# A change to a kernel

A Trainium2 kernel in raw Bass. Each change is traced through the code before it is run; then its result is given, and at the end why.

## The inputs

From the reference program:

~~~python
D_MODEL = 1024
BATCH = 1
SEQ = 1024
DEPTH = 1
GDN_HEADS = 4
GDN_HEAD_DIM = 128
GDN_WIDTH = GDN_HEADS * GDN_HEAD_DIM
CONV_WIDTH = 4
CHUNK = 64
SWA_HEADS = 8
SWA_HEAD_DIM = 64
SWA_WIDTH = SWA_HEADS * SWA_HEAD_DIM
DILATED_PATTERNS = ((128, 1), (512, 4), (2048, 16))
NUM_BUCKETS = 32
MAX_DISTANCE = 2048
MIX_WIDTH = GDN_WIDTH + SWA_WIDTH
IN_SIZES = (GDN_WIDTH, GDN_WIDTH, GDN_WIDTH, GDN_WIDTH, GDN_HEADS, GDN_HEADS,
            SWA_WIDTH, SWA_WIDTH, SWA_WIDTH)
IN_COLS = sum(IN_SIZES)
D_FF = ((-(-8 * D_MODEL // 3)) + 255) // 256 * 256
RMS_EPS = 1e-6
DEPTH_2 = 2
GRID_W = 64
CTX_LEN = 256
HEAD_DIM = 64
RWKV_HEADS = 6
GQA_Q_HEADS = 6
GQA_KV_HEADS = 2
GQA_REP = GQA_Q_HEADS // GQA_KV_HEADS
NA_HEADS = 4
RWKV_W = RWKV_HEADS * HEAD_DIM
GQA_W = GQA_Q_HEADS * HEAD_DIM
GQA_KV_W = GQA_KV_HEADS * HEAD_DIM
NA_W = NA_HEADS * HEAD_DIM
D_MIX = RWKV_W + GQA_W + NA_W
DECAY_RANK = 32
ICLR_RANK = 32
D_IN = sum(_SPLIT_SIZES)
Q_BLOCK = 128
NA_WIN_ROWS = 8
def setup_inputs(seed=0):
    out = dict(first_inputs(seed))
    for name, value in second_inputs(seed + 1).items():
        if name != "x":
            out[name + "_2"] = value
    return out
def setup_inputs(seed=0):
    import zlib
    import numpy as np
    out = dict(_drawn_inputs(seed))
    spreads = {}
    factors = {'ctx_2': 8.0,
     'c_ctx_2': 5.988,
     'b_mod_2': 8.0,
     'decay_w2_2': 8.0,
     'iclr_a0_2': 3.223,
     'iclr_a2_2': 2.901,
     'rwkv_k_k_2': 28.338,
     'rwkv_k_a_2': 8.0,
     'rwkv_gn_g_2': 8.0,
     'rwkv_gn_b_2': 64.0,
     'gqa_q_norm_2': 8.0,
     'gqa_k_norm_2': 8.0,
     'na_rpb_2': 64.0,
     'ln_b_2': 4.155}
    for name, (base, spread) in spreads.items():
        noise = np.random.default_rng([zlib.crc32(name.encode()), seed]).standard_normal(out[name].shape)
        drawn = base * np.exp(spread * noise) if base else spread * noise
        out[name] = __import__('jax').numpy.asarray(drawn.astype(out[name].dtype))
    for name, factor in factors.items():
        out[name] = (out[name] * factor).astype(out[name].dtype)
    return out
~~~

## The kernel

This version passes the check below. Parts that the changes do not touch are left out, as marked.

~~~python
import numpy as np
from contextlib import ExitStack
import concourse.bass as bass
from concourse import mybir
F32 = mybir.dt.float32
ALU = mybir.AluOpType
ACT = mybir.ActivationFunctionType
AX_X = mybir.AxisListType.X
ds = bass.ds
P = 128
TOP = 53208
D = 1024
KT = D // P
SEQ = 1024
# ... lines 15 to 28 left out
BUCKETS, MAX_DISTANCE = 32, 2048
# ... lines 30 to 66 left out
def dilated_table():
    dist = SEQ - 1 - np.arange(GELEN)
    d = np.maximum(dist, 1).astype(np.float32)
    half = BUCKETS // 2
# ... lines 71 to 81 left out
        self.sem = ctx.enter_context(nc.semaphore(name))
        self.planned = start
class Steps:
    def __init__(self, signal, names, iterations, by=1):
        names = names.split() if isinstance(names, str) else names
        self.sem, self.base, self.by = signal.sem, signal.planned, by
        self.index = {name: i for i, name in enumerate(names)}
        assert len(self.index) == len(names)
        signal.planned += by * len(names) * iterations
    def at(self, it, name):
        return it * (self.by * len(self.index)) + (self.base + self.by * (self.index[name] + 1))
    def last(self, it, name):
        return it * (self.by * len(self.index)) + (self.base + self.by * (self.index[name] + 1 - len(self.index)))
    def before(self, it, n):
        return it * (self.by * len(self.index)) + (self.base + self.by * n)
class Core:
    def __init__(self, nc, ctx, io):
        self.nc, self.io = nc, io
        self.arena = ctx.enter_context(nc.sbuf_tensor("arena", [P, TOP], F32))
        self.psum = ctx.enter_context(nc.psum_tensor("psum", [P, 8, 512], F32))
# ... lines 102 to 108 left out
        self.moved = [Signal(nc, ctx, f"moved{i}") for i in range(24)]
# ... lines 110 to 133 left out
        self.psum = core.psum[:, bank0:8, :]
# ... lines 135 to 139 left out
        self.moved = [Signal(nc, ctx, f"{name}_moved{i}") for i in range(12)]
        self.stages = []
class Room:
    def __init__(self, *areas):
        self.areas = [list(a) for a in areas]
    def take(self, core, *shape):
        n = int(np.prod(shape))
        area = next(a for a in self.areas if a[0] + n <= a[1])
        area[0] += n
        return core.region(area[0] - n, *shape)
class Stage:
    steps = 0
# ... lines 152 to 179 left out
        for _ in main or ():
            pass
        for _ in side:
            pass
        for _ in second:
# ... lines 185 to 199 left out
class Gemm(Stage):
    def __init__(self, core, mats, pieces, segments, moving, splits, kind, unroll, out, stage=None):
        super().__init__(core)
        self.mats, self.pieces, self.moving, self.splits, self.kind = mats, pieces, moving, splits, kind
# ... lines 204 to 214 left out
    def plan(self, col, first, n):
        c, whole = self.c, max(n // self.U, 1)
        U = min(self.U, n)
# ... lines 218 to 257 left out
    def run_pe(self, pe):
        def body(L, it):
            g = 0
            for u in range(L["U"]):
                for s, (n0, n1) in enumerate(self.splits):
                    for m in range(len(self.mats)):
                        bank = g % 4
                        steps = L["act"] if g % 2 == 0 else L["dve"]
# ... lines 266 to 280 left out
        at = it * (L["U"] * self.tok) + ((L["first"] + u) * self.tok + n0)
# ... lines 282 to 293 left out
                                eng.wait_ge(self.c.moved[u].sem, it * 16 + L["moved"][u])
# ... lines 295 to 313 left out
    def run_pool(self, pool):
        if self.kind != "store":
            return
        def body(L, it):
            for u in range(L["U"]):
# ... lines 319 to 323 left out
                row = it * (L["U"] * P) + (L["first"] + u) * P
# ... lines 325 to 331 left out
class Proj(Stage):
    def __init__(self, core, w, tiles, moving, splits, out, ring, nring, eighth=(), silu=()):
        super().__init__(core)
        self.eighth, self.silu = eighth, silu
        self.w, self.tiles, self.moving, self.splits, self.out, self.ring, self.nring = w, tiles, moving, splits, out, ring, nring
# ... lines 337 to 340 left out
        self.s_pe = Steps(core.pe, names, 1)
        self.s_act = Steps(core.act, names, 1)
# ... lines 343 to 349 left out
        self.steps = len(names)
    def unit(self, i):
        return self.c.W[:, i % 4 * 1024:i % 4 * 1024 + 1024].rearrange("p (k f) -> p k f", k=KT)
    def wait_stored(self, eng, row):
        i = [r for _, r in self.tiles].index(row)
        eng.wait_ge(self.c.stored[i % self.nring].sem, self.out_base[i % self.nring] + 16 * (i // self.nring + 1))
    def sp(self, sp):
        E, A, last = self.s_pe, self.s_act, len(self.splits) - 1
        def load(i):
            col = self.tiles[i][0]
            sp.dma_start(self.unit(i), self.w[:, :, col:col + P]).then_inc(self.c.w_in[i % 4].sem, 16)
# ... lines 361 to 364 left out
        for i, (_, row) in enumerate(self.tiles):
# ... lines 366 to 369 left out
            sp.dma_start(self.out[row * P:(row + 1) * P, 0:self.tok],
                         self.ring[:, i % self.nring, :]).then_inc(self.c.stored[i % self.nring].sem, 16)
# ... lines 372 to 374 left out
        E, A = self.s_pe, self.s_act
# ... lines 376 to 387 left out
    def run_act(self, act):
        E, A = self.s_pe, self.s_act
        g = 0
        for i in range(len(self.tiles)):
            for s, (n0, n1) in enumerate(self.splits):
# ... lines 393 to 401 left out
                else:
                    act.copy(dst, src).then_inc(A.sem, 1)
# ... lines 404 to 406 left out
        for _ in range(self.steps):
# ... lines 408 to 410 left out
class TokenNorm(Stage):
# ... lines 412 to 419 left out
        self.s_pe = Steps(core.pe, [f"t{t}_{h}" for t in range(n) for h in range(2)], 1)
# ... lines 421 to 427 left out
        self.s_act, self.s_dve = Steps(core.act, act, 1), Steps(core.dve, dve, 1)
# ... lines 429 to 432 left out
        E, A, Dv = self.s_pe, self.s_act, self.s_dve
# ... lines 434 to 442 left out
    def half(self, t, h):
        return [(k, self.dst[:, k, t * P:(t + 1) * P], self.c.psum[:, 2 * (t % 2) + h, k % 4 * P:(k % 4 + 1) * P])
                for k in range(4 * h, 4 * h + 4)]
    def run_act(self, act):
        E, A, Dv = self.s_pe, self.s_act, self.s_dve
        for i in range(self.n + 2):
            if i < self.n:
                act.wait_ge(Dv.sem, Dv.at(0, f"ss{i}"))
                act.activation(self.st[:, i, 1:2], self.st[:, i, 0:1], ACT.Sqrt, scale=1.0 / D, bias=EPS).then_inc(A.sem, 1)
            if i > 1:
                act.wait_ge(E.sem, E.at(0, f"t{i - 2}_0"))
# ... lines 454 to 456 left out
    def run_dve(self, dve):
        E, A, Dv = self.s_pe, self.s_act, self.s_dve
        for i in range(self.n + 2):
            if i < self.n:
                x = self.rows[:, i, :]
                dve.wait_ge(self.sems[i].sem, self.base[i] + 16)
                if i > 1:
                    dve.wait_ge(E.sem, E.at(0, f"t{i - 2}_1"))
                dve.tensor_tensor_reduce(self.zs[:, i % 2, :], x, x, 1.0, 0.0, ALU.mult, ALU.add, self.st[:, i, 0:1])
                dve.drain().then_inc(Dv.sem, 1)
            if 0 < i <= self.n:
                t = i - 1
                dve.wait_ge(A.sem, A.at(0, f"sd{t}"))
# ... lines 470 to 472 left out
            if i > 1:
                dve.wait_ge(E.sem, E.at(0, f"t{i - 2}_1"))
# ... lines 475 to 478 left out
    def __init__(self, src, dst, at=None, scale=None, shift=None, gate=None):
        self.src, self.dst, self.at, self.scale, self.shift, self.gate = src, dst, at, scale, shift, gate
class TokenGemm(Stage):
    def __init__(self, core, room, w, lhs, tiles, kind, rows, dst=None, group=1, again=False, extra=(), after=()):
        super().__init__(core)
        self.w, self.lhs, self.tiles, self.kind, self.dst, self.group, self.again = w, lhs, tiles, kind, dst, group, again
        self.extra, self.after, self.row_src = extra, after, rows
        n, take = len(tiles), lambda *shape: room.take(core, *shape)
        self.K, self.n = len(w), n
# ... lines 488 to 493 stand in the diff
        lag = 2 if group == 1 else 1
        self.mid = [self.groups[g - lag] if self.turned and g >= lag else [] for g in range(len(self.groups))]
        self.end = [t for grp in self.groups[len(self.groups) - lag:] for t in grp] if self.turned else []
        if extra:
            self.mid[0] = [f"x{e}" for e in range(len(extra))]
        self.resident = self.K <= 8
        self.chunks = self.K * (1 if self.resident else len(self.groups))
# ... lines 501 to 512 left out
        for i, name in enumerate(rows):
# ... lines 514 to 516 left out
        for g, grp in enumerate(self.groups):
            half = self.K // 2
            turns = [f"t{t}_{h}" for t in self.mid[g] for h in range(2)]
# ... lines 520 to 527 stand in the diff
                dve += evs + [f"{x}{t}" for t in grp for x in ("y", "mu")] + [f"{x}{t}" for x in ("ss", "ri", "z") for t in grp]
        pe += [f"t{t}_{h}" for t in self.end for h in range(2)]
        act += [f"ev{t}" for t in self.end]
        dve += [f"ev{t}" for t in self.end]
        self.s_pe, self.s_act, self.s_dve = Steps(core.pe, pe, 1), Steps(core.act, act, 1), Steps(core.dve, dve, 1)
        for j in range(self.chunks):
            g, k = (len(self.groups) - 1, j) if self.resident else divmod(j, self.K)
# ... lines 535 to 539 left out
    def bank(self, t, h):
        return self.c.psum[:, 2 * (t % 2) + h, :]
# ... lines 542 to 544 left out
        before = sum(1 for e in range(len(self.extra)) if e == t % 2)
        return self.x_base[t % 2] + 16 * (before + t // 2 + 1)
    def wait_product(self, eng, t, g):
        E = self.s_pe
        eng.wait_ge(E.sem, E.at(0, f"u{g}_{self.K - 1}"))
        if t > 1:
            eng.wait_ge(self.c.moved[2 + t % 2].sem, self.z_base[t % 2] + 16 * (t // 2))
            if self.turned:
                eng.wait_ge(E.sem, E.at(0, f"t{t - 2}_1"))
    def sp(self, sp):
        E = self.s_pe
        for j in range(self.chunks):
# ... lines 557 to 566 left out
            sp.dma_start(self.chunk(j), self.w[j % self.K]).then_inc(self.c.w_in[j % 8].sem, 16)
    def run_pool(self, pool):
        c, E, Dv = self.c, self.s_pe, self.s_dve
# ... lines 570 to 573 left out
        def load(t):
            if t < 2 and t < len(self.extra):
                pool.wait_ge(E.sem, E.at(0, f"tx{t}_1"))
            pool.dma_start(self.x[:, t % 2, :], self.tiles[t].src).then_inc(c.moved[t % 2].sem, 16)
# ... lines 578 to 586 left out
    def run_pe(self, pe):
        ps, E, A, Dv = self.c.psum, self.s_pe, self.s_act, self.s_dve
        ident = self.c.const("ident")
        used = [None, None]
        def turn(t):
# ... lines 592 to 601 left out
            for h, st in ((0, A), (1, Dv)):
                if used[s] is not None:
                    pe.wait_ge(st.sem, st.at(0, f"ev{used[s]}"))
# ... lines 605 to 608 left out
            used[s] = t
        for g, grp in enumerate(self.groups):
            for k in range(self.K):
                j = k if self.resident else g * self.K + k
                if k == self.K // 2:
                    for t in self.mid[g]:
                        turn(t)
                if g == 0 or not self.resident:
# ... lines 617 to 623 stand in the diff
                ins.then_inc(E.sem, 1)
        for t in self.end:
            turn(t)
    def half(self, t, h):
        at, s = self.tile(t).at, self.slot(t)
        return [(k, self.dst[:, k, at:at + P], self.c.psum[:, 4 + 2 * s + h, k % 4 * P:(k % 4 + 1) * P])
                for k in range(4 * h, 4 * h + 4)]
    def run_act(self, act):
        E, A, Dv = self.s_pe, self.s_act, self.s_dve
        nm, ss, sd, nb = [lambda t, i=i: self.st[:, t % 2, i:i + 1] for i in range(4)]
        def out(t):
            x = self.tile(t)
            act.wait_ge(E.sem, E.at(0, f"t{t}_0"))
            for k, dst, src in self.half(t, 0):
# ... lines 638 to 640 left out
                    ins = act.activation(dst, src, ACT.Copy, scale=x.scale(k))
            ins.then_inc(A.sem, 1)
        for g, grp in enumerate(self.groups):
# ... lines 644 to 651 stand in the diff
                for name in ("ss", "ss2_") if self.again else ("ss",):
                    for t in grp:
                        act.wait_ge(Dv.sem, Dv.at(0, f"{name}{t}"))
                        act.activation(sd(t), ss(t), ACT.Sqrt, scale=1.0 / D, bias=EPS).then_inc(A.sem, 1)
                continue
            for t in grp:
                act.wait_ge(self.c.moved[t % 2].sem, self.x_landed(t))
                act.activation(self.x[:, t % 2, :], self.x[:, t % 2, :], ACT.Copy, scale=ALPHA).then_inc(A.sem, 1)
            for t in grp:
                act.wait_ge(Dv.sem, Dv.at(0, f"mu{t}"))
                act.activation(self.sq[:, t % 2, :], self.z[:, t % 2, :], ACT.Square, bias=nm(t)).then_inc(A.sem, 1)
            for t in grp:
                act.wait_ge(Dv.sem, Dv.at(0, f"ss{t}"))
                act.activation(sd(t), ss(t), ACT.Sqrt, scale=1.0 / D, bias=LN_EPS).then_inc(A.sem, 1)
            for t in grp:
                act.wait_ge(Dv.sem, Dv.at(0, f"ri{t}"))
                act.activation(self.sq[:, t % 2, :], self.z[:, t % 2, :], ACT.Identity, bias=nb(t), scale=sd(t)).then_inc(A.sem, 1)
        for t in self.end:
            out(t)
    def run_dve(self, dve):
        E, A, Dv = self.s_pe, self.s_act, self.s_dve
        nm, ss, sd, nb = [lambda t, i=i: self.st[:, t % 2, i:i + 1] for i in range(4)]
        HALF = (slice(0, 512), slice(512, D))
        loaded = set()
        def out(t):
            x = self.tile(t)
            dve.wait_ge(E.sem, E.at(0, f"t{t}_1"))
            for k, dst, src in self.half(t, 1):
                if x.shift:
                    ins = dve.tensor_scalar(dst, src, x.scale(k), x.shift(k), ALU.mult, ALU.add)
# ... lines 682 to 684 left out
        def row(name):
            if name not in loaded:
                dve.wait_ge(*self.row_end[name])
# ... lines 688 to 693 stand in the diff
                dve.tensor_tensor_reduce(z[:, HALF[0]], z[:, HALF[0]], z[:, HALF[1]], 1.0, 0.0, ALU.add, ALU.add, ss(t))
                dve.drain().then_inc(Dv.sem, 1)
            for t in grp:
                z = self.z[:, t % 2, :]
# ... lines 698 to 707 stand in the diff
            if not self.again:
                return
            for t in grp:
                z = self.z[:, t % 2, :]
                dve.tensor_tensor_reduce(self.sq[:, t % 2, :], z, z, 1.0, 0.0, ALU.mult, ALU.add, ss(t))
                dve.drain().then_inc(Dv.sem, 1)
            for t in grp:
                dve.wait_ge(A.sem, A.at(0, f"sd2_{t}"))
                dve.reciprocal(sd(t), sd(t))
                dve.drain()
                dve.tensor_scalar(self.sq[:, t % 2, :], self.z[:, t % 2, :], sd(t), None, ALU.mult).then_inc(Dv.sem, 1)
        def layer_norm(g, grp):
# ... lines 720 to 735 left out
            for t in grp:
                dve.wait_ge(A.sem, A.at(0, f"sd{t}"))
# ... lines 738 to 741 left out
            for t in grp:
# ... lines 743 to 746 left out
                dve.tensor_tensor(z, z, row("b"), ALU.add)
                dve.drain().then_inc(Dv.sem, 1)
        for g, grp in enumerate(self.groups):
            for t in self.mid[g]:
                out(t)
            (rms if self.kind == "rms" else layer_norm)(g, grp)
        for t in self.end:
            out(t)
class Modulation(Stage):
    def __init__(self, lane, room, cond, w, par, bias, ms, gates):
# ... lines 757 to 763 stand in the diff
        self.row_base = [lane.moved[2 + i].planned for i in range(2)]
        lane.moved[4].planned += 32
        self.bias_in = lane.moved[4].planned
        for l, i in self.pieces:
            for s in range(2):
                lane.moved[s].planned += 16
            for c in range(self.conds(l, i)) if i > 3 else ():
                lane.moved[2 + c].planned += 16
        self.row_end = [lane.moved[2 + i].planned for i in range(2)]
        self.steps = 4 * len(self.pieces) + 4
        self.names = [f"p{p}_{c}" for p, (l, i) in enumerate(self.pieces) for c in range(self.conds(l, i) if i > 3 else 1)]
        dve = []
# ... lines 776 to 784 stand in the diff
        return 1 if l == 1 and i > 3 else 2
    def events(self):
        for step in range(self.steps):
            p, s = divmod(step - 4, 4)
            yield (p, s // 2) if step >= 4 and f"p{p}_{s // 2}" in self.names and s % 2 else None
# ... lines 790 to 796 stand in the diff
            pool.dma_start(self.ring[:, half, :, :], src).then_inc(c.moved[half].sem, 16)
        for l in range(2):
# ... lines 799 to 828 stand in the diff
                pool.dma_start(self.gates[l][done[1]][:, 512 * (i - 4):512 * (i - 3)],
                               self.row[:, done[1], :]).then_inc(c.moved[2 + done[1]].sem, 16)
            yield
        for x in range(2):
            pool.wait_ge(c.moved[2 + x].sem, self.row_end[x])
    def run_pe(self, pe):
        ps, ones, Dv = self.c.psum[:, 0, :], self.c.const("ones"), self.s_dve
        last = None
        for done in self.events():
# ... lines 838 to 845 stand in the diff
                    ins = pe.matmul(ps[0:1, :], ones[:, 0:1], self.acc[:, 2 * (p % 2) + x, :], start=True, stop=True)
                else:
                    for c in range(2):
                        for f in range(4):
                            ins = pe.matmul(ps[:, 4 * c + f:4 * c + f + 1], self.acc[:, 2 * (p % 2) + c, f * P:(f + 1) * P],
# ... lines 851 to 854 left out
    def run_act(self, act):
        act.activation(self.sc, self.cond, ACT.Silu).then_inc(self.s_act.sem, 1)
        yield
    def run_dve(self, dve):
        ps, stores, E, Dv = self.c.psum[:, 0, :], [0, 0], self.s_pe, self.s_dve
        dve.wait_ge(self.s_act.sem, self.s_act.at(0, "silu"))
# ... lines 861 to 877 stand in the diff
            if done:
                p, x = done
                l, i = self.pieces[p]
# ... lines 881 to 895 left out
class GdnPrep(Stage):
# ... lines 897 to 906 left out
        self.s_pool = Steps(core.pool, "pads", 1)
        self.s_pe = Steps(core.pe, "sum0 sum1", GH)
        self.s_act = Steps(core.act, "silu0 sq0 silu1 sq1 silu2 std0 std1", GH)
        self.s_dve = Steps(core.dve, "conv0 conv1 conv2 out0 out1", GH)
        self.steps = 7 * GH
    def run_pool(self, pool):
        def load(h):
            for i in range(3):
                tile = h + i * GH
                self.gemm.wait_stored(pool, tile)
                pool.dma_start(self.raw[i][:, 3:], self.proj[tile * P:(tile + 1) * P, 0:SEQ]).then_inc(self.c.moved[i].sem, 16)
        for i in range(3):
            ins = pool.memset(self.raw[i][:, 0:3], 0.0)
        ins.then_inc(self.s_pool.sem, 1)
# ... lines 921 to 939 left out
    def run_act(self, act):
        A, E, Dv = self.s_act, self.s_pe, self.s_dve
        def silu(h, i):
# ... lines 943 to 945 left out
        def square(h, i):
            act.wait_ge(A.sem, A.at(h, f"silu{i}"))
            if h:
                act.wait_ge(Dv.sem, Dv.at(h - 1, f"out{i}"))
            act.activation(self.sq[i], self.cv[i], ACT.Square).then_inc(A.sem, 1)
# ... lines 951 to 965 left out
    def run_dve(self, dve):
        A, Dv = self.s_act, self.s_dve
# ... lines 968 to 987 left out
        dve.wait_ge(self.s_pool.sem, self.s_pool.at(0, "pads"))
# ... lines 989 to 1008 left out
        self.steps = 4
        self.s_pe = Steps(core.pe, "proj", 1)
        self.s_act = Steps(core.act, "beta expa abs exp ln", 1)
        self.s_dve = Steps(core.dve, "biased pos g", 1)
# ... lines 1013 to 1060 left out
class Gdn(Stage):
    RN = GN // 2
    def __init__(self, core, room, q, k, v, beta, g, out):
# ... lines 1064 to 1066 left out
        take = lambda *shape: room.take(core, *shape)
# ... lines 1068 to 1087 left out
        self.s_pe = Steps(core.pe, self.prod, 1)
# ... lines 1089 to 1095 left out
        self.s_act, self.s_dve, self.s_pool = Steps(core.act, act, 1), Steps(core.dve, dve, 1), Steps(core.pool, pool, 1)
# ... lines 1097 to 1117 left out
    def bank(self, p):
        return self.c.psum[:, self.place[p] % self.nb, :]
    def cols(self, a, c, h):
        return a[:, h * SEQ + c * P:h * SEQ + (c + 1) * P]
    def run_pool(self, pool):
        b, s, E, A, Dv = self.b, self.s_pool, self.s_pe, self.s_act, self.s_dve
        HALF = (slice(0, 64), slice(64, P))
# ... lines 1125 to 1172 left out
    def run_pe(self, pe):
        b, s, A, Dv, O = self.b, self.s_pe, self.s_act, self.s_dve, self.s_pool
        ident, up = self.c.const("ident"), self.c.const("upper")
        HALF = (slice(0, 64), slice(64, P))
# ... lines 1177 to 1231 left out
                four(out, lambda h: hh(f"wT{i}", h), lambda h: hh("S", h), False).then_inc(s.sem, 1)
# ... lines 1233 to 1301 left out
    def run_act(self, act):
        b, s, E, Dv, O = self.b, self.s_act, self.s_pe, self.s_dve, self.s_pool
        HALF = (slice(0, 64), slice(64, P))
        eight = lambda a: a.rearrange("p (i t) -> p i t", i=8)
        for r in range(-1, self.RN + 1):
            t, u = r % 2, (r + 1) % 2
            for name in self.order(r):
# ... lines 1309 to 1312 left out
                if p[:2] == "gr":
                    act.wait_ge(Dv.sem, Dv.at(0, f"dd{i}@{r}"))
                    D = b[f"D{i}{u}"]
# ... lines 1316 to 1354 left out
    def run_dve(self, dve):
        b, s, E, A, O = self.b, self.s_dve, self.s_pe, self.s_act, self.s_pool
# ... lines 1357 to 1360 left out
        for r in range(-1, self.RN + 1):
            t, u = r % 2, (r + 1) % 2
            for name in self.order(r):
                p, ps = name.split("@")[0], self.bank(name)
                i = p[-1]
                if p[:2] == "gr":
                    D, gcol = b[f"D{i}{u}"], b[f"gcol{i}{u}"]
# ... lines 1368 to 1422 left out
class GdnOut(Stage):
# ... lines 1424 to 1430 left out
        self.s_pe = Steps(core.pe, "sum", GH)
        self.s_act = Steps(core.act, "sq std", GH)
        self.s_dve = Steps(core.dve, "out", GH)
        self.steps = 6 * GH
# ... lines 1435 to 1463 left out
    def run_dve(self, dve):
        for h in range(GH):
            m = self.mix[:, h, :]
            for step in range(6):
                if step in (2, 3):
                    half = self.sq[:, 512 * (step - 2):512 * (step - 1)]
# ... lines 1470 to 1478 left out
class Attention(Stage):
    def __init__(self, core, room, pairs, n_q, n_k, units, loads, out, bias=None, extra=(), pool_bias=None, once=(), gate=None):
# ... lines 1481 to 1486 left out
        take = lambda *shape: room.take(core, *shape)
# ... lines 1488 to 1490 left out
        self.rec, self.acc, self.nm, self.zero = take(2, P), take(6, 4), take(6, 1), take(1)
# ... lines 1492 to 1508 left out
        self.s_pe, self.s_act = Steps(core.pe, pe, 1), Steps(core.act, act, 1)
        self.s_dve, self.s_pool = Steps(core.dve, dve, 1), Steps(core.pool, pool, 1)
        self.steps = self.N + 2
    def chunks(self, n):
        out, at = [], 0
# ... lines 1514 to 1553 left out
    def sp(self, sp):
        def load(it):
            for dst, src in self.loads[it]:
                sp.dma_start(dst, src).then_inc(self.c.w_in[it % 2].sem, 16)
# ... lines 1558 to 1570 left out
    def run_pool(self, pool):
        pool.memset(self.zero, 0.0)
        for ring in self.pb or []:
# ... lines 1574 to 1579 left out
        for n in range(-2, self.N):
            if n + 2 < self.N and self.wide(n + 2):
# ... lines 1582 to 1584 left out
                for j in range(2):
                    for m in old:
                        pool.wait_ge(self.s_dve.sem, self.s_dve.at(0, f"m{m}_{self.groups(m) - 1}_{j}"))
                    self.pool_bias(pool, self, it, j, q, self.pb[n % 2][j]).then_inc(self.s_pool.sem, 1)
            yield
    def run_pe(self, pe):
        ps, E, A, Dv = self.c.psum, self.s_pe, self.s_act, self.s_dve
        ident, ones = self.c.const("ident"), self.c.const("ones")
        HALF = (slice(0, 64), slice(64, P))
# ... lines 1594 to 1612 left out
        def values(n, g):
# ... lines 1614 to 1617 left out
            pe.wait_ge(A.sem, A.at(0, f"c{n}_{g}_1"))
# ... lines 1619 to 1656 left out
    def run_act(self, act):
        ps, E, A, Dv = self.c.psum, self.s_pe, self.s_act, self.s_dve
        for n in range(-2, self.N + 1):
            if self.first(n):
                it = self.items[n][0]
                for b in range(self.vb):
                    act.wait_ge(E.sem, E.at(0, f"v{it}_{b}"))
                    w = min(512, self.nkt * P - 512 * b)
                    act.copy(self.vT[:, it % 2, 512 * b:512 * b + w], ps[:, 2 + b % 2, 0:w]).then_inc(A.sem, 1)
            for g in range(max(self.groups(n), 2)):
                if g < self.groups(n):
                    at, w, _ = self.chunks(n)[g]
                    for j in range(2):
# ... lines 1670 to 1672 left out
                        act.copy(self.pt[n % 2][j][:, at:at + w], ps[:, 2 + j, 0:w]).then_inc(A.sem, 1)
# ... lines 1674 to 1682 left out
    def run_dve(self, dve):
        ps, E, A, Dv, O = self.c.psum, self.s_pe, self.s_act, self.s_dve, self.s_pool
        dve.memset(self.acc[:, :, :], 3e38)
        dve.drain().then_inc(Dv.sem, 1)
        dve.wait_ge(O.sem, O.at(0, "zero"))
        for n in range(-2, self.N + 1):
            for g in range(self.rounds(n)):
                m, x = n + 2, (n + 2) % 3
                if g < self.groups(m):
# ... lines 1692 to 1696 left out
                    if g == 0 and m >= 3:
                        dve.wait_ge(E.sem, E.at(0, f"t{m - 3}_{self.groups(m - 3) - 1}_1"))
                        dve.wait_ge(A.sem, A.at(0, f"e{m - 3}_1"))
                    for j in range(2):
                        add = self.zero.broadcast_to([P, w])
                        if self.pool_bias and self.wide(m):
                            dve.wait_ge(O.sem, O.at(0, f"b{m}_{j}"))
                            add = self.pb[m % 2][j][:, at:at + w]
                        elif self.bias:
                            add = self.bias(self, it, j, q)[:, at:at + w]
                        dve.tensor_tensor_reduce(self.p[x][j][:, at:at + w], ps[:, j, 0:w], add, -1.0, 3e38, ALU.add, ALU.min,
                                                 self.acc[:, 2 * x + j, g:g + 1]).then_inc(Dv.sem, 1)
# ... lines 1709 to 1722 left out
            if self.real(n + 2):
                dve.drain()
                x, c = (n + 2) % 3, self.groups(n + 2)
                if c > 1:
                    dve.tensor_reduce(self.nm[:, 2 * x:2 * x + 2, 0], self.acc[:, 2 * x:2 * x + 2, 0:c], AX_X, ALU.min)
# ... lines 1728 to 1730 left out
class DilatedBias(Stage):
    def __init__(self, core, rel, table, flat, band, buf):
        super().__init__(core)
        self.rel, self.table, self.flat, self.band = rel, table, flat, band
        self.r = buf[0:BUCKETS + 1, 0:BH]
        self.t = buf[0:BUCKETS + 1, 8:8 + GELEN]
# ... lines 1737 to 1743 stand in the diff
        pool.dma_start(self.r, self.rel).then_inc(self.c.moved[0].sem, 16)
        pool.dma_start(self.t, self.table).then_inc(self.c.moved[0].sem, 16)
        yield
        yield
        yield
        pool.wait_ge(self.s_act.sem, self.s_act.at(0, "f"))
        pool.dma_start(self.flat, self.f).then_inc(self.c.moved[0].sem, 16)
# ... lines 1751 to 1756 stand in the diff
        pe.wait_ge(self.c.moved[0].sem, self.base + 32)
        for s in range(3):
            n = min(512, GELEN - 512 * s)
# ... lines 1760 to 1793 left out
class RwkvPrep(Stage):
# ... lines 1795 to 1813 left out
        self.s_pool = Steps(core.pool, "one", 1)
        self.s_ld = Steps(core.dve, "L0 fix", 1)
        self.s_la = Steps(core.act, "L1", 1)
        self.s_pe = Steps(core.pe, "zw0 za0 ksum zw1 za1 bsum", RT)
        self.s_act = Steps(core.act, "sw0 ic0 sq x0 kstd sw1 ic1 x1", RT)
        self.s_dve = Steps(core.dve, "kkr c0 kmax conv out0 c1 out1 bon bonus", RT)
        self.steps = 3 + 11 * RT + 1
    def wait_out(self, eng, i, n):
        eng.wait_ge(self.c.moved[4 + i].sem, self.out_base[i] + 16 * n)
    def run_pool(self, pool):
        b, Dv = self.b, self.s_dve
        def load(i, tile):
            self.gemm.wait_stored(pool, tile)
            pool.dma_start(b[f"raw{i}"], self.proj[tile * P:(tile + 1) * P, :]).then_inc(self.c.moved[i].sem, 16)
# ... lines 1828 to 1832 left out
        pool.drain().then_inc(self.s_pool.sem, 1)
# ... lines 1834 to 1866 left out
    def run_pe(self, pe):
        b, E, A, Dv, ps = self.b, self.s_pe, self.s_act, self.s_dve, self.c.psum
        def row(lhs, rhs):
            for s, (x, y) in enumerate(T3):
                ins = pe.matmul(ps[:, s, 0:y - x], lhs, rhs[:, x:y], start=True, stop=True)
            ins.then_inc(E.sem, 1)
# ... lines 1873 to 1906 left out
        b, E, A, Dv, ps = self.b, self.s_pe, self.s_act, self.s_dve, self.c.psum
# ... lines 1908 to 1960 left out
        b, E, A, Dv, ps = self.b, self.s_pe, self.s_act, self.s_dve, self.c.psum
# ... lines 1962 to 2072 left out
class Rwkv(Stage):
# ... lines 2074 to 2101 left out
        self.s_pe = Steps(core.pe, self.prod, 1)
        self.s_act = Steps(core.act, [p for p in self.prod if self.on_act[p]], 1)
# ... lines 2104 to 2112 left out
        self.s_dve = Steps(core.dve, dve, 1)
        self.s_pool = Steps(core.pool, ["F", "fc"] + [f"{x}@{n}" for n in range(NCH) for x in
                            ["I0", "M1_0", "I1", "M1_1", "IT0", "IT1"] + [f"M{l}_{p}" for l in range(2, 6) for p in range(2)]], 1)
# ... lines 2116 to 2131 left out
    def bank(self, p):
        return self.c.psum[:, self.place[p] % self.nb, 0:384]
# ... lines 2134 to 2136 left out
    def sp(self, sp):
        E, A = self.s_pe, self.s_act
        def load(n, part, i):
            for d, c in ((0, n), (1, self.back(n))):
                for x in part:
                    src = self.rw[x + str(d) if x != "V" else "V"].rearrange("(j p) t -> p j t", p=P)[:, :, c * P:(c + 1) * P]
                    sp.dma_start(tri(self.b[f"{x}{d}{n % 2}"]), src).then_inc(self.c.w_in[3 * (n % 2) + i].sem, 16)
# ... lines 2144 to 2165 left out
        b, s, E, A, Dv = self.b, self.s_pool, self.s_pe, self.s_act, self.s_dve
# ... lines 2167 to 2198 left out
    def run_pe(self, pe):
        b, s, O, A, Dv = self.b, self.s_pe, self.s_pool, self.s_act, self.s_dve
        ident = self.c.const("ident")
        HALF = (slice(0, 64), slice(64, 128))
# ... lines 2203 to 2214 left out
        for n in range(NCH + 1):
# ... lines 2216 to 2226 left out
                                      tile(r, d, p, j, h if kind != "E" else 1)) for p in range(2)]
                    for p in range(2):
                        ins[p].then_inc(s.sem, 1)
            if n > 0:
                T = (n - 1) % 2
# ... lines 2232 to 2347 left out
    def run_act(self, act):
        b, s, E, O, Dv = self.b, self.s_act, self.s_pe, self.s_pool, self.s_dve
# ... lines 2350 to 2374 left out
    def run_dve(self, dve):
        b, s, E, O, A = self.b, self.s_dve, self.s_pe, self.s_pool, self.s_act
# ... lines 2377 to 2382 left out
        for n in range(NCH + 1):
            for name in self.order(n):
# ... lines 2385 to 2395 left out
                elif p[:2] == "x5" or p[:3] == "xT5":
# ... lines 2397 to 2403 left out
                    half = slice(64, 128) if p[1] == "T" else slice(0, 64)
# ... lines 2405 to 2420 left out
class RwkvOut(Stage):
# ... lines 2422 to 2430 left out
        self.s_pe = Steps(core.pe, "mean0 mean1 var0 var1", RT)
        self.s_act = Steps(core.act, "mean0 mean1 sq std0 std1", RT)
        self.s_dve = Steps(core.dve, "sum cen out", RT)
        self.steps = 9 * RT
    def run_pool(self, pool):
        Dv, moved = self.s_dve, self.c.moved
# ... lines 2437 to 2457 left out
        E, A, Dv = self.s_pe, self.s_act, self.s_dve
# ... lines 2459 to 2478 left out
        E, A, Dv = self.s_pe, self.s_act, self.s_dve
# ... lines 2480 to 2497 left out
    def run_dve(self, dve):
        E, A, Dv, moved = self.s_pe, self.s_act, self.s_dve, self.c.moved
        for j in range(RT):
            a = self.a[j % 2]
            for step in range(9):
# ... lines 2503 to 2510 left out
                if step in (6, 7):
                    half = self.t[:, 640 * (step - 6):640 * (step - 5)]
# ... lines 2513 to 2523 left out
class GqaPrep(Stage):
# ... lines 2525 to 2541 left out
        self.s_pe = Steps(core.pe, "sum rot", 4)
        self.s_act = Steps(core.act, "sq std", 4)
        self.s_dve = Steps(core.dve, "norm out", 4)
        self.steps = 14
    def run_pool(self, pool):
        c, Dv = self.c, self.s_dve
        def load(j):
            self.gemm.wait_stored(pool, 13 + j)
            pool.dma_start(self.x[:, j % 2, :], self.proj[(13 + j) * P:(14 + j) * P, :]).then_inc(c.moved[8 + j % 2].sem, 16)
# ... lines 2551 to 2581 left out
        ps, E, A, Dv = self.c.psum, self.s_pe, self.s_act, self.s_dve
# ... lines 2583 to 2604 left out
        E, A = self.s_pe, self.s_act
# ... lines 2606 to 2648 left out
GRID, WIN_R, WIN_C = 64, 8, 16
# ... lines 2650 to 2687 left out
def second_block(nc, core, a, p2, fac, ms, gate_rows, h, h_at, x_home):
# ... lines 2689 to 2698 left out
    for l in range(2):
# ... lines 2700 to 2714 left out
        row = lambda tile: proj[tile * P:(tile + 1) * P, :]
# ... lines 2716 to 2762 left out
def rope_tables():
    t = np.arange(SEQ)
    inv = 10000.0 ** (-np.arange(16, dtype=np.float32) / 16)
    row, col = (t // GRID).astype(np.float32), (t % GRID).astype(np.float32)
# ... lines 2767 to 2796 left out
def program(nc, a, upto=999, first=0):
    with ExitStack() as ctx:
# ... lines 2799 to 2819 left out
        proj = nc.dram_tensor("proj1", (28 * P, SEQ), F32, kind="Internal").ap()
        kview = lambda w: w.rearrange("(k p) f -> p k f", p=P)
        token = lambda src, t: src[t * P:(t + 1) * P, :]
        two = [(0, 512), (512, 1024)]
# ... lines 2824 to 2933 left out
~~~

## The check

Each version is built for the chip and then run in the instruction-level simulator with its race detector on. The run must end, and the outputs must be finite and agree with the reference within bounds. A version can fail by a data race, a semaphore race, a deadlock, NaN or inf, wrong values, a read of memory that it has not written, or a refusal by the build. The simulator fills memory that was never written with NaN and refuses most reads of bytes that still belong to an earlier tile.

## Change 1, to the kernel above

~~~diff
--- before.py
+++ after.py
@@ -488,6 +488,7 @@
         self.x, self.z = take(2, D), take(2, D)
         self.sq = take(2, D) if again or kind == "ln" else None
         self.rows = {name: take(D) for name in rows}
+        self.y = take(2, D) if group == 2 else None
         self.st = take(2, 4)
         self.groups = [list(range(t, t + group)) for t in range(0, n, group)]
         self.turned = dst is not None
@@ -520,8 +521,10 @@
             pe += [f"u{g}_{k}" for k in range(half)] + turns + [f"u{g}_{k}" for k in range(half, self.K)]
             evs = [f"ev{t}" for t in self.mid[g]]
             if kind == "rms":
-                act += evs + [f"{x}{t}" for x in ("q", "sd") for t in grp] + ([f"sd2_{t}" for t in grp] if again else [])
-                dve += evs + [f"ss{t}" for t in grp] + [f"{x}{t}" for t in grp for x in ("y", "z")]
+                act += evs + [f"y{t}" for t in grp if group == 2 and t % 2]
+                act += [f"{x}{t}" for x in ("q", "sd") for t in grp] + ([f"sd2_{t}" for t in grp] if again else [])
+                dve += evs + [f"y{t}" for t in grp if group == 2 and t % 2 == 0] + [f"ss{t}" for t in grp]
+                dve += [f"{x}{t}" for t in grp for x in (("z",) if group == 2 else ("y", "z"))]
                 dve += [f"ss2_{t}" for t in grp] + [f"zs{t}" for t in grp] if again else []
             else:
                 act += evs + [f"{x}{t}" for x in ("xa", "sq", "sd", "n") for t in grp]
@@ -617,7 +620,8 @@
                     pe.wait_ge(self.c.w_in[j % 8].sem, self.in_base[j % 8] + 16 * (j // 8 + 1))
                 for t in grp:
                     if k == 0 and t > 1:
-                        pe.wait_ge(Dv.sem, Dv.at(0, f"y{t - 2}"))
+                        taken = A if self.y and t % 2 else Dv
+                        pe.wait_ge(taken.sem, taken.at(0, f"y{t - 2}"))
                     for h in range(2):
                         ins = pe.matmul(self.bank(t, h), self.lhs(k, t), self.chunk(j)[:, 512 * h:512 * h + 512],
                                         start=(k == 0), stop=(k == self.K - 1))
@@ -644,8 +648,18 @@
             for t in self.mid[g]:
                 out(t)
             if self.kind == "rms":
+                for t in grp[1:]:
+                    act.wait_ge(E.sem, E.at(0, f"u{g}_{self.K - 1}"))
+                    for h in range(2):
+                        ins = act.copy(self.y[:, t % 2, 512 * h:512 * h + 512], self.bank(t, h))
+                    ins.then_inc(A.sem, 1)
                 for t in grp:
                     self.wait_product(act, t, g)
+                    if self.y:
+                        taken = A if t % 2 else Dv
+                        act.wait_ge(taken.sem, taken.at(0, f"y{t}"))
+                        act.activation(self.z[:, t % 2, :], self.y[:, t % 2, :], ACT.Square).then_inc(A.sem, 1)
+                        continue
                     for h in range(2):
                         ins = act.activation(self.z[:, t % 2, 512 * h:512 * h + 512], self.bank(t, h), ACT.Square)
                     ins.then_inc(A.sem, 1)
@@ -688,6 +702,11 @@
                 loaded.add(name)
             return self.rows[name]
         def rms(g, grp):
+            for t in grp[0:1] if self.y else ():
+                dve.wait_ge(E.sem, E.at(0, f"u{g}_{self.K - 1}"))
+                for h in range(2):
+                    ins = dve.tensor_copy(self.y[:, t % 2, HALF[h]], self.bank(t, h))
+                ins.then_inc(Dv.sem, 1)
             for t in grp:
                 z = self.z[:, t % 2, :]
                 dve.wait_ge(A.sem, A.at(0, f"q{t}"))
@@ -698,10 +717,14 @@
                 dve.wait_ge(A.sem, A.at(0, f"sd{t}"))
                 dve.reciprocal(sd(t), sd(t))
                 dve.drain()
-                for h in range(2):
-                    dve.scalar_tensor_tensor(out=z[:, HALF[h]], in0=self.bank(t, h), scalar=sd(t), in1=row("g")[:, HALF[h]],
-                                             op0=ALU.mult, op1=ALU.mult)
-                dve.drain().then_inc(Dv.sem, 1)
+                if self.y:
+                    dve.scalar_tensor_tensor(out=z, in0=self.y[:, t % 2, :], scalar=sd(t), in1=row("g"), op0=ALU.mult, op1=ALU.mult)
+                    dve.drain()
+                else:
+                    for h in range(2):
+                        dve.scalar_tensor_tensor(out=z[:, HALF[h]], in0=self.bank(t, h), scalar=sd(t), in1=row("g")[:, HALF[h]],
+                                                 op0=ALU.mult, op1=ALU.mult)
+                    dve.drain().then_inc(Dv.sem, 1)
                 dve.wait_ge(self.c.moved[t % 2].sem, self.x_landed(t))
                 dve.tensor_tensor(z, z, self.x[:, t % 2, :], ALU.add)
                 dve.drain().then_inc(Dv.sem, 1)
@@ -757,7 +780,7 @@
         super().__init__(lane)
         take = lambda *shape: room.take(lane, *shape)
         self.cond, self.w, self.par, self.ms, self.gates, self.bias_src = cond, w, par, ms, gates, bias
-        self.sc, self.ring, self.acc, self.tmp = take(KT, 2), take(2, 4, 512), take(4, 512), take(2, 512)
+        self.sc, self.ring, self.acc = take(KT, 2), take(2, 4, 512), take(4, 512)
         self.bias, self.row = take(2, D)[0:1], take(2, 512)[0:1]
         self.pieces = [(l, i) for l in range(2) for i in range(6)]
         self.ring_base = [lane.moved[i].planned for i in range(2)]
@@ -776,9 +799,6 @@
         for step, done in enumerate(self.events()):
             dve += [f"h{step // 4}_{step % 4 // 2}"] if step % 2 and step // 4 < len(self.pieces) else []
             dve += [f"p{done[0]}_{done[1]}"] if done else []
-        both = [f"acc{p}" for p, piece in enumerate(self.pieces) if self.conds(*piece) == 2]
-        self.s_pool = Steps(lane.pool, [x for p in range(len(self.pieces)) for x in (f"h{p}_0", f"h{p}_1")
-                                        if f"acc{p}" in both], 1)
         self.s_pe, self.s_dve = Steps(lane.pe, self.names, 1), Steps(lane.dve, dve, 1)
         self.s_act = Steps(lane.act, "silu", 1)
     def conds(self, l, i):
@@ -790,7 +810,7 @@
     def used(self, p):
         return [n for n in self.names if n.startswith(f"p{p}_")][-1]
     def run_pool(self, pool):
-        c, E, O, Dv = self.c, self.s_pe, self.s_pool, self.s_dve
+        c, Dv = self.c, self.s_dve
         def load(p, half):
             l, i = self.pieces[p]
             src = self.w[l].rearrange("(k p) f -> p k f", p=P)[:, 4 * half:4 * half + 4, 512 * i:512 * i + 512]
@@ -799,30 +819,11 @@
             pool.dma_start(self.bias[:, l, :], self.bias_src[l]).then_inc(c.moved[4].sem, 16)
         load(0, 0)
         load(0, 1)
-        pool.wait_ge(self.s_act.sem, self.s_act.at(0, "silu"))
         for step, done in enumerate(self.events()):
             p, s = divmod(step, 4)
-            if p < len(self.pieces):
-                half, two = s // 2, self.conds(*self.pieces[p]) == 2
-                if two:
-                    if s % 2 == 0:
-                        pool.wait_ge(c.moved[half].sem, self.ring_base[half] + 16 * (p + 1))
-                    if s == 0 and p > 1:
-                        pool.wait_ge(E.sem, E.at(0, self.used(p - 2)))
-                    acc = self.acc[:, 2 * (p % 2) + 1, :]
-                    for k in range(2 * s, 2 * s + 2):
-                        w, tmp = self.ring[:, half, k % 4, :], self.tmp[:, k % 2, :]
-                        pool.tensor_scalar(acc if k == 0 else tmp, w, self.sc[:, k, 1:2], None, ALU.mult)
-                        pool.drain()
-                        if k:
-                            pool.tensor_tensor(acc, acc, tmp, ALU.add)
-                    if s % 2:
-                        pool.drain().then_inc(O.sem, 1)
-                if s % 2 and p + 1 < len(self.pieces):
-                    if two:
-                        pool.wait_ge(O.sem, O.at(0, f"h{p}_{half}"))
-                    pool.wait_ge(Dv.sem, Dv.at(0, f"h{p}_{half}"))
-                    load(p + 1, half)
+            if s % 2 and p + 1 < len(self.pieces):
+                pool.wait_ge(Dv.sem, Dv.at(0, f"h{p}_{s // 2}"))
+                load(p + 1, s // 2)
             if done and self.pieces[done[0]][1] > 3:
                 l, i = self.pieces[done[0]]
                 pool.wait_ge(Dv.sem, Dv.at(0, f"p{done[0]}_{done[1]}"))
@@ -838,8 +839,6 @@
             if done:
                 p, x = done
                 pe.wait_ge(Dv.sem, Dv.at(0, f"h{p}_1"))
-                if self.conds(*self.pieces[p]) == 2:
-                    pe.wait_ge(self.s_pool.sem, self.s_pool.at(0, f"h{p}_1"))
                 if last:
                     pe.wait_ge(Dv.sem, Dv.at(0, last))
                 if self.pieces[p][1] > 3:
@@ -861,17 +860,20 @@
         for step, done in enumerate(self.events()):
             p, s = divmod(step, 4)
             if p < len(self.pieces):
-                half, acc = s // 2, self.acc[:, 2 * (p % 2), :]
+                half = s // 2
                 if s % 2 == 0:
                     dve.wait_ge(self.c.moved[half].sem, self.ring_base[half] + 16 * (p + 1))
                 if s == 0 and p > 1:
                     dve.wait_ge(E.sem, E.at(0, self.used(p - 2)))
                 for k in range(2 * s, 2 * s + 2):
                     w = self.ring[:, half, k % 4, :]
-                    if k == 0:
-                        dve.tensor_scalar(acc, w, self.sc[:, k, 0:1], None, ALU.mult)
-                    else:
-                        dve.scalar_tensor_tensor(out=acc, in0=w, scalar=self.sc[:, k, 0:1], in1=acc, op0=ALU.mult, op1=ALU.add)
+                    for x in range(self.conds(*self.pieces[p])):
+                        acc = self.acc[:, 2 * (p % 2) + x, :]
+                        if k == 0:
+                            dve.tensor_scalar(acc, w, self.sc[:, k, x:x + 1], None, ALU.mult)
+                        else:
+                            dve.scalar_tensor_tensor(out=acc, in0=w, scalar=self.sc[:, k, x:x + 1], in1=acc,
+                                                     op0=ALU.mult, op1=ALU.add)
                     ins = dve.drain()
                 if s % 2:
                     ins.then_inc(Dv.sem, 1)
@@ -1737,7 +1739,7 @@
         self.f = buf[0:BH, 8 + GELEN:8 + 2 * GELEN]
         self.base = core.moved[0].planned
         core.moved[0].planned += 16 * 4
-        self.steps = 4
+        self.steps = 12
         self.s_pe = Steps(core.pe, "f", 1)
         self.s_act = Steps(core.act, "f", 1)
     def run_pool(self, pool):
@@ -1751,6 +1753,8 @@
         pool.wait_ge(self.c.moved[0].sem, self.base + 48)
         for_all = self.flat.unsqueeze(1).broadcast_to([BH, P, GELEN])
         pool.dma_start(self.band, for_all).then_inc(self.c.moved[0].sem, 16)
+        for _ in range(8):
+            yield
         pool.wait_ge(self.c.moved[0].sem, self.base + 64)
     def run_pe(self, pe):
         yield
~~~

### Trace

1. The diff, hunk by hunk.
 - TokenGemm init: `self.y = take(2, D) if group == 2 else None`, 2048 fp32 per partition from the stage's room.
 - Step names: for kind "rms" with group 2, `y{odd}` moves to the act list and `y{even}` to the front of the dve list; the later `y` disappears.
 - run_pe: the bank-reuse wait takes act or dve by parity; banks 0 to 3.
 - run_act: odd tiles are copied from PSUM to `y`, and Square reads `y`.
 - run_dve: even tiles are copied to `y`, and the scaling reads `y`.
 - Modulation: `tmp` and `s_pool` are removed, Pool keeps only DMAs, and DVE accumulates both conditions.
 - DilatedBias: steps go from 4 to 12, with eight yields before Pool's last wait.

2. Name counts for group 2, tiles 0 and 1, not `again`. The act list is evs, y1, q0, q1, sd0, sd1. run_act performs `out`, one increment per `for t in grp[1:]` (tile 1), two q increments (the `continue` skips only the old form), then two sd. These match. The dve list is evs, y0, ss0, ss1, z0, z1. run_dve increments once on the second `tensor_copy`, twice in the ss loop and once per tile on the z drain. The new branch's drain after `scalar_tensor_tensor` has no increment, which matches the removed later `y`. With group 1, `grp[1:]` is empty, `self.y` is None, and the old names "y","z" stand. The counts agree.

3. Kind "ln" with group 2 would set `self.y` while act has no `y` name, so `taken.at(0, f"y{t - 2}")` would fail to find it at t = 3. Is there such a call? The call sites are left out. Modulation's `pieces` has six 512-column pieces per layer, that is three rows of D, which suggests the ALPHA/LN_EPS user has only a K = 8 product per layer. No printed line shows an ln stage with group 2, so this cannot be followed to a failure.

4. PSUM banks. Tile 0 uses banks 0 and 1, tile 1 uses 2 and 3. In group 1, PE at k = 0 for t = 2 waits Dv `y0` and for t = 3 waits A `y1`. The only readers left in the group-2 path are the copies: DVE for even, act for odd, each incremented on its second half. Square now reads SBUF. Both copies wait for `u{g}_{K - 1}`, the last product of both tiles. DVE reads banks 0/1 while act reads 2/3, so no shared bank. The Trainium skill's PSUM page states that a bank collision between two engines needs the same bank and quadrant; here the banks differ. Turns use banks from 4 upward.

5. First reads of `y`. Square of an even tile waits Dv `y{t}`; of an odd tile it waits act's own `y{t}`. DVE's scaling of the odd tile follows `A.at(0, f"sd{t}")`, which lies after y and q on act. For the even tile, DVE wrote it itself, act waited on that increment, and DVE then waited q and sd, so the write is complete. `z` is complete as well: q writes it, the ss reduction drains, then the scaling overwrites it and drains before the add.

6. Reuse of `y[:, 0]`, for t = 2. The readers of tile 0 were Square q0, which DVE waited for in group 0, and DVE's own scaling, drained. Closed.

7. Reuse of `y[:, 1]`, for t = 3. Act's copy waits only `u{1}_{K - 1}`, and it stands before `wait_product`. Does that order it after DVE's scaling of tile 1? Act itself had waited only for `ss1`. Through PE: `y0` and `y1` are now early increments, so the k = 0 wait does not help. At `k == self.K // 2`, PE runs `turn(t)` for `mid[1]`, which with lag 1 is groups[0], so it transposes tiles 0 and 1. The transposed data is the finished z (or sq when `again`). Act's own `out(t)` for `mid[1]` also precedes the copy and waits `t1_0`. In a turned stage the copy is therefore behind the scaling, provided turn's left-out wait (lines 592 to 601) covers z, which its read demands.

8. If the stage is `again`, act also waits `ss2_` of both tiles, after DVE's z loop. Only a group-2 rms stage that is neither turned nor `again` would race. The lag choice `2 if group == 1 else 1` affects only turned stages, and its group-2 branch points to a turned group-2 stage. The constructor call is left out; the printed lines favour the ordered case.

9. `z` reuse. Square still comes after `wait_product`, which waits for the store of t - 2 and its turn. Deadlock? PE in group 1 waits y0 and y1; DVE's y0 and act's y1 wait only for group 0's products after `out(mid[0])`, whose turns precede `u0_{K-1}` on PE. DVE then waits q, act waits DVE's y, and DVE's copy precedes its q wait. There is no cycle. PE's mid turn waits z of the previous group, which needs only earlier events.

10. Operands. The copies read PSUM in fp32 and write SBUF. The new `scalar_tensor_tensor` over 1024 columns has both tensor inputs in SBUF starting at partition 0. Space: 8 KiB per partition in a room whose bounds are left out; no total can be formed. Whether that room still has a live earlier reader is also not printed.

11. Modulation accumulation. For p = 0: s = 0 handles k = 0, 1 and s = 1 handles k = 2, 3 from ring half 0; s = 2 and 3 handle k = 4 to 7 from half 1. At each k, x = 0 and x = 1 write acc rows `2 * (p % 2) + x`, then the drain. The read of acc at k + 1 therefore follows a drain. Column `self.sc[:, k, x:x + 1]` is within [KT, 2], and DVE waits `silu` first. For pieces with l = 1, i > 3, x is only 0, as PE uses.

12. Waits removed with Pool's block. The ring refill waits `Dv h{p}_{s // 2}`, which now follows both conditions' reads. PE's wait on `h{p}_1` now covers both acc rows. The acc reuse at p > 1 waits `used(p - 2)`, the last matmul name of that piece; for i > 3 that is `_1` when both exist, and for i ≤ 3 one product covers both c. Pool's silu wait guarded only its own read of `sc`. Dropping `s_pool` would shift any later planned values of that lane's pool signal at construction, consistently. PE's step for piece p - 2 falls at 4p - 3 or 4p - 1, before DVE's step 4p, so the wait can be met. In lines shown, neither `tmp` nor `O` is read any more.

13. DilatedBias. Pool yields three times as printed, issues `flat`, waits base + 48, issues the band DMA, yields eight times, then waits base + 64. The count is still 16 * 4. The wait remains before Pool's generator ends, so a next stage's Pool code comes after it. Source `flat` has landed before the band DMA. The pacing code is left out; the step total rose by the same eight yields. The other engines finish their generators earlier.

14. Weighing. Name counts, banks, semaphores and Modulation's hand-over close on printed lines. The riskiest access is act's early copy into `y[:, 1]`, closed by the mid turn ahead of `u{g}_{K-1}` and `out(t)` on act. What remains rests on unprinted call sites: room size, ln with group 2, an unturned stage. The forecast is a pass.

Verdict before the run: it passes the check (chance of passing: 77 in 100).

### Result

The version passed the check. It also gave the right result on a Trainium2 chip.

## Why change 1 passed

A near version failed with a data race:

~~~text
PsumBankConflict: PSUM bank conflict (core 0): Activation READ(psum) and the earlier DVE READ(psum) both use PSUM bank 0, partitions 0-31, and nothing orders them: the earlier instruction is DVE instruction #981 and engine Activation is only synchronized with DVE instructions through #972.
Prior Instruction I-36086 : DVE TensorCopy wait:S[pe_step]>=1638 out=[dt.float32@arena_set+48141:[[53208, 128], [1, 512]]] in=[dt.float32@psum_set:[[4096, 128], [1, 512]]] 
Current Instruction I-30539 : ACT Activation wait:S[pe_step]>=1638 out=[dt.float32@arena_set+45069:[[53208, 128], [1, 512]]] in=[dt.float32@psum_set:[[4096, 128], [1, 512]], 0, 1, 0] func=ActivationFunctionType.Square 
~~~

From that version to this one (the hunks that bear on the fault; one other is left out):

~~~diff
--- before.py
+++ after.py
@@ -620,7 +621,6 @@
                 for t in grp:
                     if k == 0 and t > 1:
-                        pe.wait_ge(Dv.sem, Dv.at(0, f"y{t - 2}"))
-                        if self.y:
-                            pe.wait_ge(A.sem, A.at(0, f"q{t - 2}"))
+                        taken = A if self.y and t % 2 else Dv
+                        pe.wait_ge(taken.sem, taken.at(0, f"y{t - 2}"))
                     for h in range(2):
                         ins = pe.matmul(self.bank(t, h), self.lhs(k, t), self.chunk(j)[:, 512 * h:512 * h + 512],
@@ -649,6 +649,16 @@
                 out(t)
             if self.kind == "rms":
+                for t in grp[1:]:
+                    act.wait_ge(E.sem, E.at(0, f"u{g}_{self.K - 1}"))
+                    for h in range(2):
+                        ins = act.copy(self.y[:, t % 2, 512 * h:512 * h + 512], self.bank(t, h))
+                    ins.then_inc(A.sem, 1)
                 for t in grp:
                     self.wait_product(act, t, g)
+                    if self.y:
+                        taken = A if t % 2 else Dv
+                        act.wait_ge(taken.sem, taken.at(0, f"y{t}"))
+                        act.activation(self.z[:, t % 2, :], self.y[:, t % 2, :], ACT.Square).then_inc(A.sem, 1)
+                        continue
                     for h in range(2):
                         ins = act.activation(self.z[:, t % 2, 512 * h:512 * h + 512], self.bank(t, h), ACT.Square)
@@ -693,5 +703,5 @@
             return self.rows[name]
         def rms(g, grp):
-            for t in grp if self.y else ():
+            for t in grp[0:1] if self.y else ():
                 dve.wait_ge(E.sem, E.at(0, f"u{g}_{self.K - 1}"))
                 for h in range(2):
~~~

The riskiest place is the PSUM hand-over in a group-2 rms stage. Before the change, `Square` read a bank and DVE read it only after `sd{t}` on the same tile, so the two reads were ordered. Early copies remove that ordering.

The near version copied every tile on DVE (`for t in grp if self.y else ():`) and left act's `Square` reading `self.bank(t, h)`. Its message shows both instructions waiting only for `S[pe_step]>=1638` and reading bank 0: DVE's TensorCopy is #981, while act was synchronized with DVE only through #972. Two reads suffice: the Trainium skill's PSUM page says that ScalarE and VectorE reads of one bank × quadrant raise a collision, and the message agrees.

Here each bank has one reader. DVE takes `grp[0:1]`, act takes `grp[1:]`, and `Square` reads `self.y` after `act.wait_ge(taken.sem, taken.at(0, f"y{t}"))`. PE refills a bank only after `taken = A if self.y and t % 2 else Dv` confirms that bank's own reader. The deciding rule comes from the message and that skill page; the ordering comes from the code. The chip run also gave the right result.

The trace in hindsight. Step 4 decided it: the banks divide as 0/1 for DVE and 2/3 for act, with `Square` moved to SBUF, which is exactly what the near version lacked. Step 7's transposed data, step 13's pacing and step 10's room size rest on left-out lines, and step 3's reading of the ln call sites is a guess. The result settles, for this build and run, the room size and the ln doubt, and that no race on `y[:, 1]` was met; whether the stage is turned or `again` remains unprinted.

To carry over. When a PSUM evacuation is moved earlier, list every engine that still reads the bank: a ScalarE read and a VectorE read of one bank × quadrant need an order between them too, or each bank × quadrant needs a single reader whose completion PE waits for.
